# A change to a kernel

A Trainium2 kernel in raw Bass. Each change is traced through the code before it is run; then its result is given, and at the end why.

## The inputs

From the reference program:

~~~python
D_MODEL = 1024
BATCH = 1
SEQ = 512
DEPTH = 1
HEAD_DIM = 64
NSA_HEADS = D_MODEL // (2 * HEAD_DIM)
NSA_KV_GROUPS = max(1, NSA_HEADS // 4)
NSA_HPG = NSA_HEADS // NSA_KV_GROUPS
NSA_CMP_LEN = 32
NSA_CMP_STRIDE = 16
NSA_CMP_HID = 128
NSA_SEL_BLOCK = 64
NSA_SEL_TOP = 16
NSA_WINDOW = 512
NSA_Q_CHUNK = 64
MOBA_HEADS = D_MODEL // (2 * HEAD_DIM)
MOBA_BLOCK = 256
MOBA_TOP = 3
MOBA_Q_CHUNK = 32
N_EXPERTS = 32
TOP_K = 4
D_FF = 1024
SWIGLU_LIMIT = 7.0
SWIGLU_ALPHA = 1.702
MOE_BLOCK = 128
EPS = 1e-6
NEG = -1e30
FORCE_SCORE = 1e4
NSA_W = NSA_HEADS * HEAD_DIM
NSA_KV_W = NSA_KV_GROUPS * HEAD_DIM
MOBA_W = MOBA_HEADS * HEAD_DIM
MIX_W = NSA_W + MOBA_W
IN_WIDTHS = (NSA_W, NSA_KV_W, NSA_KV_W, NSA_KV_W, NSA_KV_W, NSA_KV_W, NSA_KV_W,
             3 * NSA_HEADS, MOBA_W, MOBA_W, MOBA_W)
IN_W = sum(IN_WIDTHS)
_gather_blocks = jax.vmap(jax.vmap(lambda blocks, idx: blocks[idx]))
MIX_WIDTH = D_MODEL
DA_HEADS = 4
DA_QK_DIM = 64
DA_V_DIM = 2 * DA_QK_DIM
def setup_inputs(seed=0):
    out = dict(first_inputs(seed))
    for name, value in second_inputs(seed + 1).items():
        if name != "x":
            out[name + "_2"] = value
    return out
def setup_inputs(seed=0):
    import zlib
    import numpy as np
    out = dict(_drawn_inputs(seed))
    spreads = {}
    factors = {'ada_b': 3.011,
     'ln1_g': 8.0,
     'ln2_g': 4.075,
     'nsa_q_gain': 8.0,
     'nsa_k_gain': 8.0,
     'nsa_cmp_pos': 3.671,
     'moba_q_gain': 8.0,
     'moba_k_gain': 8.0,
     'router_b': 4.09,
     'exp_b1': 8.0,
     'exp_b2': 8.0,
     'norm_w_2': 3.894,
     'q_norm_w_2': 8.0,
     'k_norm_w_2': 8.0,
     'lambda_q1_2': 8.0,
     'lambda_k1_2': 8.0,
     'lambda_q2_2': 5.86,
     'lambda_k2_2': 4.655,
     'subln_w_2': 8.0}
    for name, (base, spread) in spreads.items():
        noise = np.random.default_rng([zlib.crc32(name.encode()), seed]).standard_normal(out[name].shape)
        drawn = base * np.exp(spread * noise) if base else spread * noise
        out[name] = jnp.asarray(drawn.astype(out[name].dtype))
    for name, factor in factors.items():
        out[name] = (out[name] * factor).astype(out[name].dtype)
    return out
~~~

## The kernel

This version passes the check below. Parts that the changes do not touch are left out, as marked.

~~~python
from contextlib import ExitStack
import concourse.bass as bass
from concourse import mybir
F32 = mybir.dt.float32
I32 = mybir.dt.int32
U32 = mybir.dt.uint32
ALU = mybir.AluOpType
ACT = mybir.ActivationFunctionType
X = mybir.AxisListType.X
P = 128
S = 512
D = 1024
NT = S // P
ND = D // P
EPS = 1e-6
NEG = 1e30
HD = 64
# ... lines 18 to 20 left out
NEXP, TOPK, FF = 32, 4, 1024
CAP = 128
QUAD = 32
SLOTS = 12
SW = 256
FIRST_SLOT = 7
# ... lines 27 to 32 left out
def chunk_plan():
# ... lines 34 to 41 left out
    at, before = FIRST_SLOT, {}
    for name, part, n in plan:
        before[name, part] = at
        at += n
    moe = at
    assert moe % SLOTS == 0
    after = [("w_in_2", i, 1) for i in (4, 5, 0, 1, 2, 3, *range(6, 14))] + [("w_out_2", i, 1) for i in range(4)]
    at = moe + SLOTS * NEXP
    for name, part, n in after:
        before[name, part] = at
# ... lines 52 to 60 left out
    assert len(quads) == NEXP and n == NEXP
    return quads, ranks
def two_block_layer(nc, x, vec_rows_in, misc_in, ada_w, w_in, nsa_cmp_pos, nsa_cmp_w1, nsa_cmp_w2, w_out, router_w,
                    exp_w1, exp_b1, exp_w2, exp_b2, w_in_2, w_out_2, out):
    PLAN, AFTER, PLACE, MOE0 = chunk_plan()
    QUADS, RANK_AT = expert_places()
    ROWS_BY = [QUAD * sum(QUADS[:n]) for n in range(NEXP + 1)]
    PARTS, PUTS = {2: 1, 3: 2, 4: 2}, {2: 1, 3: 2, 4: 1}
    PARTS_BY = [sum(PARTS[q] for q in QUADS[:n]) for n in range(NEXP + 1)]
# ... lines 70 to 75 stand in the diff
        def sem(name):
            return ctx.enter_context(nc.semaphore(name))
        bank = [ctx.enter_context(nc.psum_tensor(f"bank{i}", [P, 512], F32)) for i in range(8)]
        ring = sb("ring", [P, SLOTS, 8, SW])
        ringf = ring[:, :, :, :].rearrange("p s k c -> p (s k c)")
        resT = sb("resT", [P, ND, S])
        hT = sb("hT", [P, ND, S])
        ident = sb("ident", [P, P])
        ones = sb("ones", [P, P])
# ... lines 85 to 89 left out
        mod = sb("mod", [P, 48])
# ... lines 91 to 108 left out
        omix = room(OM, [NT, D])
# ... lines 110 to 125 left out
        cmp_bias = room(6144, [2 * NT * 4, CMP_N])
        cmp_s = room(7168, [2 * NT * 4, CMP_N])
        cmp_pT = room(WK + 1024, [2, S])
        vc_diag = qkT[:, 6, :].rearrange("p (g c) -> p g c", g=2)
        ada_sum = (2 * [room(6144 + SW * n, [SW]) for n in range(8)] +
                   [omix[:, n // 2, 512 + SW * (n % 2):512 + SW * (n % 2 + 1)] for n in range(8)])
        ada_row = room(6144, [512])
        hid = room(OM + 1536, [4, CMP_N])
        hid4 = room(OM + 1664, [2, 4, CMP_N])
# ... lines 135 to 140 stand in the diff
        gate_part = room(OM + 3072, [S])
        kv_turned = [room(OM, [S]), room(OM + 512, [S])]
        nsa_gate = sb("nsa_gate", [P, NT, 24])
        xg = room(0, [D])
        xgT = [room(1024 + D * n, [ND, CAP]) for n in range(2)]
        actT = room(3072, [4, 8, QUAD])
        zeros = room(3072, [D])
        onehot = room(4096, [NT, CAP])
        route = room(4608, [NT, NEXP, 4])
# ... lines 150 to 159 left out
        ybuf = room(OM + 3072, [D])
        g_t, l_t, s_t, act_t = (room(BI + D * n, [4, SW]) for n in range(4))
# ... lines 162 to 169 left out
        y_rows = [room(at, [D]) for at in (0, D, 2 * D, BI)]
# ... lines 171 to 174 left out
        b2_keep = room(OM, [D], NEXP)
        h2_rows = room(BI, [NT, D])
# ... lines 177 to 219 left out
        junk = small[:, junk_c:junk_c + 1]
        row_ok = small[:, valid_c:valid_c + NT]
        a1, a2 = small[:, a1_c:a1_c + 8], small[:, a2_c:a2_c + 8]
        gain = small[:, g_c:g_c + 6]
        lam = small[:, lam_c:lam_c + 6]
        o_cell = small[:, o_c:o_c + 4]
        eps = small[:, eps_c:eps_c + 1]
        col32 = small[:, 62:63]
# ... lines 228 to 233 stand in the diff
        vec_in, x_in, gate_in = sem("vec_in"), sem("x_in"), sem("gate_in")
        gate_t, gate_ok = sem("gate_t"), sem("gate_ok")
        q_in = sem("q_in")
        rt_in, lam_in = sem("rt_in"), sem("lam_in")
        pool_c = sem("pool_c")
        consts = sem("consts")
        dv = sem("dv")
        ac = sem("ac")
# ... lines 242 to 244 left out
        mod_a, mod_ok = sem("mod_a"), sem("mod_ok")
# ... lines 246 to 253 left out
        c_in, c_pe, c_dv, c_ac = sem("c_in"), sem("c_pe"), sem("c_dv"), sem("c_ac")
# ... lines 255 to 257 left out
        class BlockSignals:
            def __init__(self, n):
# ... lines 260 to 263 left out
                self.rows, self.dst, self.y, self.y_ok, self.put, self.free = (
                    sem(n + w) for w in ("rows", "dst", "y", "y_ok", "put", "free"))
        main, over = BlockSignals("m_"), BlockSignals("o_")
        main.rows_in, main.lookup, main.place, main.source = xg, onehot, meta, src_i
        over.rows_in, over.lookup, over.place, over.source = over_xg, over_onehot, over_meta, over_src_i
        w1_used, w2_used = sem("w1_used"), sem("w2_used")
# ... lines 270 to 272 left out
        waited_sp, waited_pe, waited_dve, waited_pool = (sem("waited_" + n) for n in ("sp", "pe", "dve", "pool"))
        exp_ok, over_in = sem("exp_ok"), sem("over_in")
# ... lines 275 to 286 left out
        last_of, reads, by_pe, by_dve = {}, {}, 0, 0
        for name, part, _ in PLAN:
            dve_reads = name == "ada" and part not in ADA_PE
            by_dve, by_pe = by_dve + dve_reads, by_pe + (not dve_reads)
            reads[PLACE[name, part]] = -by_dve if dve_reads else by_pe
        USED0 = by_pe
        for name, part, _ in PLAN:
            last_of[PLACE[name, part]] = reads.get(PLACE[name, part] - SLOTS, 0)
# ... lines 295 to 301 stand in the diff
                eng.wait_ge(landed[slot(m)], 16 * fill_of(m))
        def chunk(name, part=0):
            return ring[:, slot(PLACE[name, part]), :, :]
        def t_job(name, part, col, dst, g=None, scale=None):
            return dict(kind="T", name=name, part=part, col=col, dst=dst,
                        how="norm" if g is not None else "plain", g=g, scale=scale)
        def v_job(name, part, col, width, i0, dst, how="plain"):
            return dict(kind="V", name=name, part=part, col=col, width=width, i0=i0, dst=dst, how=how,
# ... lines 310 to 312 left out
        nsa_jobs += [dict(kind="G", how="sigmoid", dst=nsa_gate[:, :, :], name=None, g=None, scale=None)]
# ... lines 314 to 347 left out
        def pe_project(pe, jobs, h0=None, after={}, half={}):
# ... lines 349 to 361 left out
            first = next(j for j in jobs if j["kind"] == "T")
            for j in jobs:
# ... lines 364 to 370 left out
                if j["kind"] == "T":
# ... lines 372 to 380 left out
                elif j["kind"] == "V":
# ... lines 382 to 405 left out
                if j["kind"] != "G":
# ... lines 407 to 415 left out
        def slots_read(pe, n=1):
            pe.matmul(bank[7][0:32, 510:512], ident[:, 0:32], ident[:, 0:2], start=True, stop=True,
                      skip_group_check=True).then_inc(slot_used, n)
        def job_z(j):
            z = z_bank(j)
            if j["kind"] == "T":
                return z[:, :]
            if j["kind"] == "V":
                return z[:, :].rearrange("p (n w) -> p n w", w=j["width"])
            return z[:, 0:96].rearrange("p (n w) -> p n w", w=24)
        def job_r(j):
            r = rr[j["r_at"] % 2]
            if j["kind"] == "T":
                return r
            if j["kind"] == "V":
# ... lines 431 to 451 left out
        def act_project(act, link, jobs, after={}):
            for j in jobs:
                if j["how"] in ("plain", "root"):
                    continue
                if j["kind"] == "G":
# ... lines 457 to 461 left out
                if j["how"] == "norm":
# ... lines 463 to 466 left out
                    link(act.activation(job_r(j), mean_bank(j)[:, :], ACT.Ln, bias=eps))
# ... lines 468 to 472 left out
        def dve_project(dve, link, jobs, after={}):
# ... lines 474 to 499 left out
        for br in range(2):
            for i, h in [(i, h) for t in range(4) for i in range(NT) for h in (t, t + 4)]:
                    half = HD * (h // 4)
                    nsa_steps.append(dict(
                        q=qkT[half:half + HD, h % 4, i * P:(i + 1) * P], k=qkT[half:half + HD, 4 + br, 0:P * (i + 1)],
                        v=lambda kt, br=br: vtok[:, kt, P * br:P * br + P], vw=HD, v0=half,
                        bias=bias8[:, h, S - P * (i + 1):S], blocks=i + 1,
                        over=nsa_gate[:, i, 3 * h + br + 1:3 * h + br + 2], dst=omix[:, i, HD * h:HD * h + HD], add=True))
        for i, h in [(i, h) for t in range(4) for i in range(NT) for h in (2 * t, 2 * t + 1)]:
                half = HD * (h % 2)
                moba_steps.append(dict(
                    q=qkT[half:half + HD, h // 2, i * P:(i + 1) * P], k=qkT[half:half + HD, 4 + h // 2, 0:P * (i + 1)],
                    v=lambda kt, h=h: vtok[:, kt, P * (h // 2):P * (h // 2) + P], vw=HD, v0=half,
                    bias=bias8[:, h, S - P * (i + 1):S], blocks=i + 1,
                    i=i, half=h % 2))
        for h in range(4):
            for i in range(NT):
                da_steps.append(dict(
# ... lines 518 to 520 left out
                    bias=bias4[:, h, 384 - P * i:384 - P * i + S], dst=omix[:, i, P * h:P * h + P]))
# ... lines 522 to 530 left out
        def pe_attend(pe, steps, banks_free=None):
# ... lines 532 to 538 left out
            def turn(st):
# ... lines 540 to 545 left out
                for b in range(st["blocks"]):
                    mm = pe.transpose(bank[3 + n % 3][:, b * P:(b + 1) * P], st["p"][:, b * P:(b + 1) * P],
                                      ident[:, :])
# ... lines 549 to 565 left out
        def act_attend(act, steps):
# ... lines 567 to 573 left out
            for m, st in enumerate(steps):
# ... lines 575 to 580 left out
                act.activation(st["p"][:, 0:w], st["p"][:, 0:w], ACT.Exp, scale=-1.0,
                               bias=mn[:, n % 4:n % 4 + 1], accum_out=ls[:, n % 4:n % 4 + 1]).then_inc(s_exp, 1)
# ... lines 583 to 605 left out
        def dve_attend(dve, link, steps, beside=False):
# ... lines 607 to 622 left out
            for m in range(len(steps) + 3):
                if m < len(steps):
# ... lines 625 to 629 left out
                    dve.tensor_tensor_reduce(out=st["p"][:, 0:w], in0=bank[n % 3][:, 0:w], in1=st["bias"],
# ... lines 631 to 638 left out
        def mixed_turned(pe, t):
            if t >= 2:
                pe.wait_ge(mixT_ok, t - 1)
            for i in range(NT):
                mm = pe.transpose(bank[6 + t % 2][:, i * P:(i + 1) * P], omix[:, i, t * P:(t + 1) * P], ident[:, :])
            mm.then_inc(mixT_t, 1)
        def pe_moba(pe):
# ... lines 646 to 650 left out
            def turn(st):
# ... lines 652 to 654 left out
                for b in range(st["blocks"]):
                    mm = pe.transpose(bank[4 + n % 2][:, b * P:(b + 1) * P], st["p"][:, b * P:(b + 1) * P], ident[:, :])
# ... lines 657 to 680 left out
        def act_moba(act):
# ... lines 682 to 691 left out
            for m, st in enumerate(moba_steps):
# ... lines 693 to 699 left out
                act.activation(st["p"][:, 0:w], st["p"][:, 0:w], ACT.Exp, scale=-1.0,
                               bias=mn[:, n % 4:n % 4 + 1], accum_out=ls[:, n % 4:n % 4 + 1]).then_inc(s_exp, 1)
# ... lines 702 to 705 left out
        def dve_moba(dve, link):
# ... lines 707 to 715 left out
            for m in range(len(moba_steps) + 2):
                if m < len(moba_steps):
# ... lines 718 to 726 left out
                    dve.tensor_tensor_reduce(out=st["p"][:, 0:w], in0=bank[n % 4][:, 0:w], in1=st["bias"],
# ... lines 728 to 741 left out
        def pe_da(pe):
            def turn(st):
# ... lines 744 to 747 left out
                for b in range(NT):
                    mm = pe.transpose(bank[7 - 7 * (n % 2)][:, b * P:(b + 1) * P], da_p[(n - O_MOBA) % 3][0][:, b * P:(b + 1) * P],
                                      ident[:, :])
# ... lines 751 to 766 left out
        def da_exps(act, j):
            for m in range(2):
# ... lines 769 to 772 left out
                act.activation(da_p[j % 3][m], da_p[j % 3][m], ACT.Exp, scale=-1.0,
                               bias=mn[:, n % 4:n % 4 + 1], accum_out=ls[:, n % 4:n % 4 + 1]).then_inc(s_exp, 1)
# ... lines 775 to 785 left out
        def da_minima(dve, j):
            if j >= 3:
                dve.wait_ge(t_done, O_MOBA + j - 2)
            for m in range(2):
                n = O_MOBA + 2 * j + m
                dve.wait_ge(s_done, n + 1)
                dve.tensor_tensor_reduce(out=da_p[j % 3][m], in0=bank[DA_BANK[n % 4]][:, :], in1=da_steps[j]["bias"],
# ... lines 793 to 817 left out
        def act_norm(act, link, r):
# ... lines 819 to 825 left out
            link(act.activation(rr[0], bank[0][:, :], ACT.Ln, scale=1.0 / D, bias=eps))
# ... lines 827 to 831 left out
        def dve_norm(dve, link, r, scale, done):
            dve.wait_ge(rstd_ok, r + 1)
            refine_root_of(dve, link, rr[0], bank[0][:, :], 1.0 / D, sq[0])
# ... lines 835 to 837 left out
        def act_shift(act, r, shift):
            for t in range(ND):
                act.wait_ge(hs_ok, ND * r + t + 1)
                act.activation(hT[:, t, :], hT[:, t, :], ACT.Identity, bias=shift[:, t:t + 1]).then_inc(h_ok, 1)
# ... lines 842 to 872 left out
        def turn_mixed(pe, t):
            if t >= 6:
                pe.wait_ge(mixT_ok, 4 + t - 3)
            for i in range(NT):
                mm = pe.transpose(bank[TURNED_BANK[t]][:, i * P:(i + 1) * P], omix[:, i, t * P:(t + 1) * P], ident[:, :])
            mm.then_inc(mixT_t, 1)
        def result_rows(pe, t):
# ... lines 880 to 882 left out
            for i in range(NT):
                mm = pe.transpose(bank[5 + t % 2][:, P * i:P * i + P], resT[:, t, i * P:(i + 1) * P], ident[:, :])
# ... lines 885 to 888 left out
        def dve_out(dve, r, scale, res0, after={}):
# ... lines 890 to 904 left out
        def _(sp):
            def rows(ap):
                return ap.rearrange("(k p) n -> p k n", p=P)
            def load(name, part, n, m):
                if n >= MOE0 + SLOTS * NEXP:
                    after = n - MOE0 - SLOTS * NEXP
                    if after < 8:
                        sp.wait_ge(w1_used, 8 * NEXP)
                    elif after < SLOTS - 1:
                        sp.wait_ge(w2_used, 3 * NEXP)
                    elif after < SLOTS:
                        sp.wait_ge(main.y, NEXP)
                    else:
                        sp.wait_ge(slot_used, USED0 + after - SLOTS + 1)
                elif n - SLOTS >= FIRST_SLOT:
                    if last_of[n] < 0:
                        sp.wait_ge(ada_read, -last_of[n])
                    else:
                        sp.wait_ge(slot_used, last_of[n])
                dst = ring[:, slot(n), :, :]
                if name == "ada" and part in ADA_PE:
                    k, c0 = 2 * (part % 4), D * (1 - part // 4)
                    sp.dma_start(dst.rearrange("p k c -> p (k c)").rearrange("p (k c) -> p k c", k=2),
                                 rows(ada_w[0])[:, k:k + 2, c0:c0 + D]).then_inc(landed[slot(n)], 16)
                elif name == "ada":
                    sp.dma_start(dst, rows(ada_w[0])[:, :, SW * part:SW * (part + 1)]).then_inc(landed[slot(n)], 16)
                elif name == "q_nsa":
                    for t in range(2):
                        for g in range(2):
                            c0 = HD * (2 * part + t + 4 * g)
                            sp.dma_start(dst[:, :, P * t + HD * g:P * t + HD * (g + 1)], rows(w_in[0])[:, :, c0:c0 + HD])\
                              .then_inc(landed[slot(n)] if (t, g) == (1, 1) else q_in, 16)
                elif name == "cmp_w1":
                    sp.dma_start(dst.rearrange("p k c -> p (k c)").rearrange("p (m h) -> p m h", h=P),
                                 nsa_cmp_w1[0, part].rearrange("(m q) h -> q m h", q=P)).then_inc(landed[slot(n)], 16)
                else:
                    src, c0 = {"kv_cmp": (w_in, 512), "kv_slc": (w_in, 768), "kv_win": (w_in, 1024),
                               "q_moba": (w_in, 1304), "k_moba": (w_in, 1816), "v_moba": (w_in, 2328),
                               "w_out": (w_out, 0), "w_in_2": (w_in_2, 0), "w_out_2": (w_out_2, 0)}[name]
                    c0 += SW * part
# ... lines 945 to 972 stand in the diff
                  .then_inc(b1_in, 16)
            def general_path():
                sp.wait_ge(r_dv, 1)
                extra = sp.value_load(extra_i[0:1, 0:1], min_val=0, max_val=31)
                with sp.If(extra > 0):
                    with sp.Fori(0, extra) as o:
                        sp.wait_ge(w1_used, 8 * (GENERAL_AT + 1))
                        sp.wait_ge(main.y, GENERAL_AT)
# ... lines 981 to 989 stand in the diff
            sp.wait_ge(order_ok, 1)
            for n in range(1, NEXP):
# ... lines 992 to 1000 stand in the diff
            second_rows_of(e_last, NEXP - 1)
            sp.wait_ge(w1_used, 8 * NEXP)
            sp.wait_ge(main.at_ok, NEXP)
            sp.wait_ge(main.free, NEXP - 1)
            for i in range(NT):
                sp.dma_start(y_rows[i], y_dram[P * i:P * (i + 1), :]).then_inc(y_in[i], 16)
            for name, part, m in AFTER:
                load(name, part, PLACE[name, part], m)
        @block.gpsimd
        def _(pool):
# ... lines 1011 to 1016 left out
            link(pool.memset(ident[:, :], 0.0))
            pool.affine_select(out=ident[:, :], in_=ident[:, :], compare_op=ALU.not_equal, fill=1.0, base=0,
# ... lines 1019 to 1023 left out
            for c in range(4):
                rows = slice(32 * c, 32 * (c + 1))
                link(pool.tensor_copy(fold[rows, :], ident[rows, rows]))
# ... lines 1027 to 1083 left out
            def fetch(sg, n, quads):
                rows = QUAD * quads
                pool.wait_ge(sg.src, n)
                pool.sem_inc(waited_pool, 1)
                pool.indirect_dma_start(sg.rows_in[0:rows, :], None, h2_dram,
                                        bass.IndirectOffsetOnAxis(sg.source[0:rows, 0:1], 0),
# ... lines 1090 to 1092 left out
            def put_rows(sg, to, limit, index, rows):
                pool.sem_inc(waited_pool, 1)
                pool.indirect_dma_start(to, bass.IndirectOffsetOnAxis(index, 0), rows, None, bounds_check=limit,
# ... lines 1096 to 1136 left out
        def _(act):
# ... lines 1138 to 1147 left out
            act.dma_start(cw2[:, :, :], nsa_cmp_w2[0].rearrange("k p n -> p k n")).then_inc(c_in, 16)
# ... lines 1149 to 1157 left out
            link(act.activation(row_root, row_sum, ACT.Ln, scale=1.0 / D, bias=eps))
            act.activation(row_root, row_root, ACT.Exp, scale=-0.5).then_inc(rstd_ok, 1)
            act.wait_ge(mod_ok, 1)
            act_shift(act, 0, mod[:, 0:8])
# ... lines 1162 to 1164 left out
            def key_roots():
                act.preload_act_table_set("natural_log_exp_and_others")
                act.wait_ge(c_dv, C_SQ)
                link(act.activation(cs[0:CMP_N, 0, 0:2], cs[0:CMP_N, 1, 0:2], ACT.Ln, bias=eps[0:CMP_N, :], scale=1.0 / HD))
# ... lines 1169 to 1171 left out
                    act.wait_ge(c_dv, C_S + g)
                    act.activation(cmp_s[:, 16 * g:16 * g + 16, :], cmp_s[:, 16 * g:16 * g + 16, :], ACT.Exp, scale=-1.0)\
                        .then_inc(c_ac, 1)
            act_project(act, link, nsa_jobs, {4: gelu_exp, 6: key_roots, 7: cmp_exp})
            for g in range(2):
                act.wait_ge(c_pe, 6 + g)
                act.activation(cmp_pT[:, g, :], bank[5 + g][:, :], ACT.Copy).then_inc(c_ac, 1)
            act_attend(act, nsa_steps)
            act_project(act, link, moba_jobs)
# ... lines 1181 to 1188 stand in the diff
                    act.wait_ge(sum_ok, ND + t - 3)
                if t == ND - 1:
                    act.wait_ge(sum_ok, ND + t)
                    act.activation(sq_part, bank[0][:, :], ACT.Copy).then_inc(part_ok, 1)
                act.activation(sq4[t % 4], resT[:, t, :], ACT.Square).then_inc(sq_ok, 1)
            act.wait_ge(sum_ok, 2 * ND)
            link(act.activation(row_root, bank[1][:, 0:NT], ACT.Ln, scale=1.0 / (32 * D), bias=eps))
            act.activation(row_root, row_root, ACT.Exp, scale=-0.5).then_inc(rstd_ok, 1)
            act.wait_ge(hs_ok, 2 * ND)
            for i in range(NT):
# ... lines 1199 to 1205 left out
                if i == 1:
                    act.wait_ge(lg_ok, 1)
                    for j in range(NT):
                        act.activation(gates[:, j, :], lg[:, j, :], ACT.Exp, bias=m8[:, j, 7:8]).then_inc(r_ac, 1)
            act.wait_ge(r_pe, 5)
            act.activation(posmT, bank[3][0:NEXP, :], ACT.Copy).then_inc(turned_ok, 1)
            def rows_in(sg, n, to, quads):
                rows = QUAD * quads
                for a in range(2):
                    act.wait_ge(sg.xt, n + (a + 1))
# ... lines 1216 to 1222 stand in the diff
                act.activation(s_t[:, 0:quads, :], g_t[:, 0:quads, :], ACT.Sigmoid, scale=ALPHA).then_inc(sg.sig, 1)
            PIECES = {2: [(0, 512, 0)], 3: [(0, 512, 0), (512, SW, 1)], 4: [(0, 512, 0), (512, 512, 0)]}
            def rows_done(sg, n, gate, quads):
                act.wait_ge(sg.dst, n)
                act.wait_ge(sg.y, n)
# ... lines 1228 to 1234 stand in the diff
                with act.If(extra > 0):
                    with act.Fori(0, extra) as o:
                        act.wait_ge(main.free, GENERAL_AT)
                        rows_in(over, o * 2, over_xgT, 4)
                        gates_of(over, o + 1, 4)
                        rows_done(over, o + 1, over_meta_r, 4)
                        act.wait_ge(over.free, o + 2)
            rows_in(main, 0, xgT[0], QUADS[0])
            for n in range(NEXP + 1):
                if n + 1 < NEXP:
                    rows_in(main, 2 * (n + 1), xgT[(n + 1) % 2], QUADS[n + 1])
# ... lines 1246 to 1268 left out
            act.activation(lgam[:, 4, :], lgam[:, 2, :], ACT.Ln, bias=ones[:, 0:1]).then_inc(g_ac, 1)
# ... lines 1270 to 1272 left out
            link(act.activation(row_root, bank[6][:, 0:NT], ACT.Ln, scale=1.0 / (32 * D), bias=eps))
# ... lines 1274 to 1281 left out
            def inverse_roots(n):
                act.wait_ge(rt_f, n + 1)
                link(act.activation(ms[:, :], ms[:, :], ACT.Ln, scale=1.0 / P, bias=eps))
# ... lines 1285 to 1311 left out
        def _(pe):
            pe.wait_ge(vec_in, 2 * 16)
            pe.wait_ge(consts, 2)
            pe.transpose(bank[0][:, 0:86], vec_rows, ident[0:86, 0:86])
            for kv in range(2):
                mm = pe.transpose(bank[0][:, 96 + 16 * kv:96 + 16 * (kv + 1)], pos_rows[:, P * kv:P * kv + P],
                                  ident[0:CMP_L // 2, 0:CMP_L // 2])
# ... lines 1319 to 1327 left out
            def modulate_rows(ch):
# ... lines 1329 to 1336 left out
                mm.then_inc(slot_used, 1)
            def modulate_turned(a):
                pe.wait_ge(ada_sb, a + 1)
                for j in range(2):
                    mm = pe.transpose(bank[4][:, SW * a + P * j:SW * a + P * (j + 1)],
                                      ada_row[:, SW * a + P * j:SW * a + P * (j + 1)], ident[:, :])
                mm.then_inc(ada_t, 1)
            pe.wait_ge(x_in, 16)
            for t in range(ND):
                if t >= 4:
                    pe.wait_ge(xt_ok, t - 3)
                for i in range(NT):
                    mm = pe.transpose(bank[t % 4][:, i * P:(i + 1) * P], x_rows[:, i, t * P:(t + 1) * P], ident[:, :])
                mm.then_inc(xt_t, 1)
            pe.wait_ge(silu_ok, 1)
            for ch in range(EARLY):
# ... lines 1353 to 1355 left out
                if ch == 5:
                    pe.wait_ge(xt_ok, ND)
                    pe.wait_ge(sum_ok, ND - 1)
                    for i in range(NT):
                        mm = pe.matmul(bank[3][:, i * P:(i + 1) * P], row_root[:, i:i + 1].to_broadcast([P, P]),
                                       ident[:, :], start=True, stop=True)
                    mm.then_inc(sum_ok, 1)
            modulate_turned(1)
            def hidden_layer():
                pe.wait_ge(c_dv, C_LAID)
                for kv in range(2):
# ... lines 1367 to 1371 left out
                    mm.then_inc(slot_used, 1)
                pe.matmul(bank[7][:, 510:512], ident[:, :], ident[:, 0:2], start=True, stop=True).then_inc(c_pe, 1)
            def keys_values():
                pe.wait_ge(c_dv, C_HID)
                pe.wait_ge(c_in, 16)
# ... lines 1377 to 1382 left out
            def keys_turned():
                pe.wait_ge(c_dv, C_KN)
                pe.transpose(bank[5][:, 0:CMP_N], kc_n[:, :], ident[0:CMP_N, 0:CMP_N]).then_inc(c_pe, 1)
# ... lines 1386 to 1397 left out
            for g in range(2):
                pe.wait_ge(c_dv, C_P + g)
                for i in range(NT):
                    n = 4 * (NT * g + i)
                    mm = pe.transpose(bank[5 + g][:, P * i:P * i + P], cmp_s[:, n:n + 4, :].rearrange("p h n -> p (h n)"),
                                      ident[:, :])
# ... lines 1404 to 1434 left out
            def rows_turned(i):
                for a in range(2):
# ... lines 1437 to 1439 left out
                    for k in range(4):
                        mm = pe.transpose(bank[2 + n % 4][:, P * k:P * k + P], resT[:, 4 * a + k, i * P:(i + 1) * P],
                                          ident[:, :])
# ... lines 1443 to 1457 left out
            def indices(sg, n, route_at, quads):
                rows = QUAD * quads
                pe.wait_ge(sg.hot, n)
                for i in range(NT):
                    mm = pe.matmul(bank[4][0:rows, 0:4], sg.lookup[:, i, 0:rows], route_at[:, i, :], start=(i == 0),
                                   stop=(i == NT - 1))
                mm.then_inc(sg.idx, 1)
            def spread(sg, n, quads):
                rows, cols = QUAD * quads, 8 if quads == 3 else 4
                pe.wait_ge(sg.meta, n)
                pe.matmul(bank[4][:, 16:16 + cols], ident[:, :] if quads == 4 else repl[0:rows, :],
                          sg.place[0:rows, 0:cols], start=True, stop=True).then_inc(sg.rows, 1)
            def turn_rows(sg, n, quads, halves=range(2)):
                rows = QUAD * quads
# ... lines 1472 to 1479 stand in the diff
                    wait_slot(k)
                    w = ring[:, k, :, :].rearrange("p a b -> p (a b)").rearrange("p (h n) -> p h n", h=2)
                    for g in range(quads):
                        for c in range(4):
                            mm = pe.matmul(bank[g][QUAD * c:QUAD * (c + 1), :].rearrange("p (h n) -> p h n", h=2),
                                           rowsT[:, k, QUAD * g:QUAD * (g + 1)], w[:, :, SW * c:SW * (c + 1)],
                                           start=(k == 0), stop=(k == ND - 1))
                    if used:
                        mm.then_inc(w1_used, 1)
# ... lines 1489 to 1494 left out
            def second_layer(sg, rowsT, quads, wait_slot, used):
                for q in range(4):
                    wait_slot(8 + q)
                    for j in range(2):
                        w = ring[:, 8 + q, 4 * j:4 * j + 4, :].rearrange("p a b -> p (a b)")
                        for b, c, g, col, width in SECOND[quads]:
                            mm = pe.matmul(bank[b][QUAD * c:QUAD * (c + 1), 0:width], rowsT[:, g, 2 * q + j, :],
                                           w[:, col:col + width], start=(q == 0 and j == 0), stop=(q == 3 and j == 1))
# ... lines 1503 to 1509 stand in the diff
            for i in range(NT):
                pe.transpose(bank[2][0:NEXP, i * P:(i + 1) * P], gates[:, i, :], ident[:, :])
            for i in range(NT):
                mm = pe.transpose(bank[3][0:NEXP, i * P:(i + 1) * P], posm[:, i, :], ident[:, :])
            mm.then_inc(r_pe, 1)
            pe.wait_ge(gT_ok, 1)
            pe.wait_ge(turned_ok, 1)
            pe.wait_ge(perm_ok, 1)
# ... lines 1518 to 1529 left out
            def general_path():
                pe.wait_ge(r_dv, 1)
                extra = pe.value_load(extra_i[0:1, 0:1], min_val=0, max_val=31)
                with pe.If(extra > 0):
                    with pe.Fori(0, extra) as o:
                        pe.wait_ge(main.u_in, GENERAL_AT + 1)
                        pe.wait_ge(main.xt_ok, 2 * (GENERAL_AT + 2))
                        pe.wait_ge(main.y_ok, PARTS_BY[GENERAL_AT])
                        pe.wait_ge(b2_ok, ND)
                        indices(over, o + 1, route_o, 4)
# ... lines 1540 to 1554 stand in the diff
                    if k == 3:
                        if n >= 2:
                            pe.wait_ge(main.y_ok, PARTS_BY[n - 1])
                        if n + 1 < NEXP:
                            if n == 0:
                                pe.wait_ge(main.dst, 1)
                                pe.wait_ge(main.meta, 2)
                            spread(main, n + 2, QUADS[n + 1])
                    if k == 4 and n + 2 < NEXP:
# ... lines 1564 to 1590 left out
            for t in range(4):
                for h in range(2):
                    rows = slice(HD * h, HD * (h + 1))
                    pe.matmul(bank[4 * h + t][:, :], y_last[rows, P * t:P * (t + 1)], hot_last[rows, :], start=True,
# ... lines 1595 to 1597 left out
            for t in range(ND):
                for i in range(NT):
                    mm = pe.matmul(bank[t][:, i * P:(i + 1) * P], y_rows[i][:, P * t:P * (t + 1)], ident[:, :], start=False,
# ... lines 1601 to 1613 left out
            def roots_in_rows():
                pe.wait_ge(rstd_ok, 4)
                for i in range(NT):
                    mm = pe.matmul(bank[3][:, i * P:(i + 1) * P], row_root[:, i:i + 1].to_broadcast([P, P]), ident[:, :],
# ... lines 1618 to 1663 left out
        def _(dve):
# ... lines 1665 to 1676 left out
            dve.tensor_copy(posT[:, :, :], bank[0][:, 96:96 + CMP_L].rearrange("p (k l) -> p k l", k=2))
# ... lines 1678 to 1685 left out
            def early_sums(a):
                dve.wait_ge(slot_used, 4 * (a + 1))
                dve.tensor_copy(ada_row[:, SW * a:SW * (a + 1)], bank[6 + a][:, 0:SW]).then_inc(ada_sb, 1)
            def early_mod(a, at):
                dve.wait_ge(ada_t, a + 1)
                z = bank[4][:, SW * a:SW * (a + 1)].rearrange("p (j c r) -> p c j r", j=2, c=4)[:, :, :, 0]
                return dve.tensor_tensor(mod[:, at:at + ND].rearrange("p (c j) -> p c j", j=2), z,
# ... lines 1693 to 1700 left out
            link(dve.scalar_tensor_tensor(out=row_tmp, in0=row_sum, scalar=EPS * D, in1=row_tmp, op0=ALU.add, op1=ALU.mult))
            link(dve.tensor_scalar(row_tmp, row_tmp, -0.5 / D, 1.5, ALU.mult, ALU.add))
# ... lines 1703 to 1705 left out
            link(dve.scalar_tensor_tensor(out=a1, in0=mod[:, 8:16], scalar=1.0, in1=vecs[:, 48:56],
# ... lines 1707 to 1710 left out
            for t in range(ND):
# ... lines 1712 to 1715 left out
                if t == 2:
                    early_mod(1, 0).then_inc(mod_ok, 1)
            def lay_out():
                dve.wait_ge(turned, 4 * 16)
                for kv in range(2):
# ... lines 1721 to 1728 left out
                    for g in range(2):
                        ins = dve.tensor_copy(cmp_in[kv][:, :, CMP_N * (g + 1) - 1:CMP_N * (g + 1)],
                                              posT[:, kv, :].rearrange("p (l a) -> p l a", a=1))
# ... lines 1732 to 1805 left out
                for m in range(first, min(first + PARTS_A_JOB, len(ADA_DVE) * ND)):
                    modulate_part(dve, m)
            dve_project(dve, link, moba_jobs,
                        {j["at"]: lambda n=n: some_parts(EARLY_DVE * ND + O_NSA + PARTS_A_JOB * n) for n, j in enumerate(moba_jobs)})
            dve.wait_ge(mod_a, len(MOD_AFTER))
            link(dve.tensor_tensor(mod[:, 16:48], bank[5][:, 16:48], vecs[:, 16:48], ALU.add))
            dve.scalar_tensor_tensor(out=a2, in0=mod[:, 32:40], scalar=1.0, in1=vecs[:, 56:64],
                                     op0=ALU.add, op1=ALU.mult).then_inc(mod_ok, 1)
# ... lines 1814 to 1820 stand in the diff
            def router_parts():
                dve.wait_ge(lam_in, 16)
                dve.wait_ge(r_pe, 1)
                dve.tensor_tensor(shift_lg, bank[1][:, P:P + NEXP], rb_row, ALU.add)
                dve.wait_ge(r_pe, 2)
                dve.tensor_copy(lgT, bank[6][:, :]).then_inc(lgT_ok, 1)
            dve_out(dve, 0, mod[:, 16:24], 0, {1: router_weights, ND - 2: router_parts})
            dve.wait_ge(rstd_ok, 2)
            link(dve.tensor_tensor(row_tmp, row_root, row_root, ALU.mult))
            link(dve.scalar_tensor_tensor(out=row_tmp, in0=bank[1][:, 0:NT], scalar=EPS * 32 * D, in1=row_tmp,
                                          op0=ALU.add, op1=ALU.mult))
            link(dve.tensor_scalar(row_tmp, row_tmp, -0.5 / (32 * D), 1.5, ALU.mult, ALU.add))
# ... lines 1833 to 1881 left out
            def who(sg, base, at, rows):
                dve.tensor_tensor(sg.lookup[:, :, 0:rows], bc(base.unsqueeze(1), [P, NT, rows]), bc(at, [P, NT, rows]),
                                  ALU.is_equal).then_inc(sg.hot, 1)
            def who_at(n):
                rows = QUAD * QUADS[n]
                who(main, iota_c[:, 0:rows], posp[:, :, n:n + 1], rows)
            def sources(sg, n, rows):
# ... lines 1889 to 1891 left out
                dve.tensor_scalar(sg.source[0:rows, :], bank[4][0:rows, 0:1], float(S), None, ALU.add).then_inc(sg.src, 1)
                if rows == 3 * QUAD:
                    ins = dve.tensor_tensor(sg.place[0:rows, :].rearrange("p (g c) -> p g c", g=2),
                                            bc(bank[4][0:rows, 0:4].unsqueeze(1), [rows, 2, 4]), part_of[0:rows, :, :],
                                            ALU.mult)
                else:
                    ins = dve.tensor_copy(sg.place[0:rows, 0:4], bank[4][0:rows, 0:4])
                ins.then_inc(sg.meta, 1)
            def targets(sg, n, to, dst, quads):
                dve.wait_ge(sg.rows, n)
# ... lines 1902 to 1908 left out
            def biases(sg, e):
                settle(sg, dve.tensor_copy(b1_one.unsqueeze(2), b1T[:, :, bass.ds(e, 1)]))
# ... lines 1911 to 1953 left out
            dve.tensor_copy(repl[0:HD, :].rearrange("p (h t) -> p h t", h=2),
                            bc(ident[0:HD, 0:HD].unsqueeze(1), [HD, 2, HD]))
            link(dve.tensor_copy(repl[HD:HD + QUAD, :].rearrange("p (h t) -> p h t", h=4),
                                 bc(ident[HD:HD + QUAD, HD:HD + QUAD].unsqueeze(1), [QUAD, 4, QUAD])))
# ... lines 1958 to 1981 left out
            def general_path():
                extra = dve.value_load(extra_i[0:1, 0:1], min_val=0, max_val=31)
                with dve.If(extra > 0):
                    with dve.Fori(0, extra) as o:
# ... lines 1986 to 2013 left out
                        at = dve.value_load(pos_i[0:1, 0:1], min_val=0, max_val=NEXP - 1)
                        of = dve.value_load(exp_i[0:1, 0:1], min_val=0, max_val=NEXP - 1)
                        biases(over, of)
                        dve.tensor_copy(route_o[:, :, :], route[:, :, bass.ds(at, 1), :].rearrange("p i e c -> p i (e c)"))
                        dve.drain()
                        for i in range(NT):
                            ins = dve.tensor_scalar(over.lookup[:, i, :], iota_b[:, :], posp[:, i, bass.ds(at, 1)], None,
                                                    ALU.is_equal)
# ... lines 2022 to 2028 stand in the diff
            for n in range(NEXP):
                if n == 0:
                    e = 0
                else:
                    e = dve.value_load(order_i[0:1, n:n + 1], min_val=0, max_val=NEXP - 1)
                biases(main, e)
                if n + 2 < NEXP:
                    dve.wait_ge(main.idx, n + 3)
# ... lines 2037 to 2042 left out
                if n in B2_AT:
                    t = n - B2_AT[0]
                    dve.wait_ge(b2_t, t + 1)
                    dve.scalar_tensor_tensor(out=resT[:, t, :], in0=bank[7][:, :], scalar=mod[:, 40 + t:41 + t],
                                             in1=resT[:, t, :], op0=ALU.mult, op1=ALU.add).then_inc(b2_ok, 1)
                dve.wait_ge(w1_used, 8 * (n + 1))
# ... lines 2049 to 2058 left out
            for t in range(ND):
                dve.wait_ge(y_used, t + 1)
                dve.scalar_tensor_tensor(out=resT[:, t, :], in0=bank[t][:, :], scalar=mod[:, 40 + t:41 + t],
# ... lines 2062 to 2091 left out
            link(dve.scalar_tensor_tensor(out=row_tmp, in0=bank[6][:, 0:NT], scalar=EPS * 32 * D, in1=row_tmp,
                                          op0=ALU.add, op1=ALU.mult))
            link(dve.tensor_scalar(row_tmp, row_tmp, -0.5 / (32 * D), 1.5, ALU.mult, ALU.add))
# ... lines 2095 to 2151 left out
_INS = ["x", "vec_rows", "misc", "ada_w", "w_in", "nsa_cmp_pos", "nsa_cmp_w1", "nsa_cmp_w2", "w_out", "router_w",
        "exp_w1", "exp_b1", "exp_w2", "exp_b2", "w_in_2", "w_out_2"]
def packed(inputs):
    import numpy as _np
    rows = [_np.asarray(inputs[n]).reshape(-1, P) for n in ("ada_b", "ln1_g", "ln2_g", "norm_w_2", "c")]
    for n in ("nsa_q_gain", "nsa_k_gain", "moba_q_gain", "moba_k_gain", "q_norm_w_2", "k_norm_w_2"):
        gain = _np.asarray(inputs[n])
        rows.append(_np.concatenate([gain, gain], axis=1))
    flat = [_np.asarray(inputs[n]) for n in ("lambda_q1_2", "lambda_k1_2", "lambda_q2_2", "lambda_k2_2", "subln_w_2",
                                             "ret_decay_fwd_2", "ret_decay_bwd_2", "router_b")]
    return {**inputs, "vec_rows": _np.concatenate(rows, axis=0), "misc": _np.concatenate(flat, axis=1)}
def kernel(**inputs):
# ... lines 2164 to 2169 left out
    for name in _INS:
        a = _np.ascontiguousarray(inputs[name])
        arrays[f"in_{name}_dram"] = a
        args.append(nc.dram_tensor(f"in_{name}_dram", a.shape, mybir.dt.from_np(a.dtype), kind="ExternalInput").ap())
    args.append(nc.dram_tensor("out_0_dram", (1, S, D), F32, kind="ExternalOutput").ap())
# ... lines 2175 to 2177 left out
~~~

## The check

Each version is built for the chip and then run in the instruction-level simulator with its race detector on. The run must end, and the outputs must be finite and agree with the reference within bounds. A version can fail by a data race, a semaphore race, a deadlock, NaN or inf, wrong values, a read of memory that it has not written, or a refusal by the build. The simulator fills memory that was never written with NaN and refuses most reads of bytes that still belong to an earlier tile.

## Change 1, to the kernel above

~~~diff
--- before.py
+++ after.py
@@ -70,6 +70,7 @@
     PUTS_BY = [sum(PUTS[q] for q in QUADS[:n]) for n in range(NEXP + 1)]
     h2_dram = nc.dram_tensor("h2_rows", (S, D), F32, kind="Internal").ap()
     y_dram = nc.dram_tensor("expert_sums", (S, D), F32, kind="Internal").ap()
+    mod_dram = nc.dram_tensor("second_mod", (2, D), F32, kind="Internal").ap()
     with ExitStack() as ctx:
         def sb(name, shape, dt=F32):
             return ctx.enter_context(nc.sbuf_tensor(name, shape, dt))
@@ -135,6 +136,7 @@
         hid_t = room(OM + 1920, [4, CMP_N])
         posT = sb("posT", [P, 2, CMP_L // 2])
         cw2 = sb("cw2", [P, 2, HD])
+        mod_pairs = posT[:, :, 0:ND]
         kcT = room(OM + 2560, [CMP_N])
         kc_n = room(OM + 2560 + CMP_N, [P], CMP_N)
         gate_w, gate_all, gate_pad = room(OM + 2048, [8, 24]), room(OM + 2048, [200]), room(OM + 2240, [8])
@@ -228,6 +230,7 @@
         da_over = small[:, 44:48]
         row_sum, row_root, row_tmp = (small[:, 50 + NT * n:50 + NT * (n + 1)] for n in range(3))
         landed = [sem(f"landed{s}") for s in range(SLOTS)]
+        pair_in = landed[0:SLOTS:2]
         ada_read, ada_done = sem("ada_read"), sem("ada_done")
         ada_sb, ada_t = sem("ada_sb"), sem("ada_t")
         slot_used = sem("slot_used")
@@ -295,7 +298,8 @@
         def slot(n):
             return n % SLOTS
         def fill_of(n):
-            return (n - slot(n)) // SLOTS + (0 if slot(n) < FIRST_SLOT else 1)
+            experts = NEXP if n >= MOE0 + SLOTS * NEXP and slot(n) % 2 else 0
+            return (n - slot(n)) // SLOTS + (0 if slot(n) < FIRST_SLOT else 1) - experts
         def arrived(eng, name, part=0, slots=1):
             n = PLACE[name, part]
             for m in range(n, n + slots):
@@ -945,28 +949,27 @@
                     sp.dma_start(dst, rows(src[0])[:, :, c0:c0 + SW]).then_inc(landed[slot(n)], 16)
             for name, part, m in PLAN:
                 load(name, part, PLACE[name, part], m)
-            w1_rows = exp_w1[0].rearrange("e (k p) n -> p k e n", p=P)
-            w2_rows = exp_w2[0].rearrange("e (p q j) n -> p q e j n", p=P, j=2)
+            w1_rows = exp_w1[0].rearrange("e (m p r) n -> p m e r n", p=P, r=2)
+            w2_rows = exp_w2[0].rearrange("e (p q j) n -> p q e j n", p=P, j=4)
             b1_cols = exp_b1[0].rearrange("e (h c n) -> c e h n", h=2, c=4)
-            def first_rows(e, k, signal):
-                sp.dma_start(ring[:, k, :, :].rearrange("p a b -> p (a b)"),
-                             w1_rows[:, k, bass.ds(e, 1), :].rearrange("p e n -> p (e n)")).then_inc(signal, 16)
+            def first_rows(e, m, signal):
+                sp.dma_start(ring[:, 2 * m:2 * m + 2, :, :].rearrange("p s a b -> p (s a b)"),
+                             w1_rows[:, m, bass.ds(e, 1), :, :].rearrange("p e r n -> p (e r n)")).then_inc(signal, 16)
             def second_rows(e, q, signal):
-                sp.dma_start(ring[:, 8 + q, :, :].rearrange("p a b -> p (a b)"),
+                sp.dma_start(ring[:, 8 + 2 * q:10 + 2 * q, :, :].rearrange("p s a b -> p (s a b)"),
                              w2_rows[:, q, bass.ds(e, 1), :, :].rearrange("p e j n -> p (e j n)")).then_inc(signal, 16)
             def second_rows_of(e, n):
-                for q in range(3):
-                    sp.wait_ge(w2_used, 3 * (n - 1) + q + 1)
-                    second_rows(e, q, landed[8 + q])
+                sp.wait_ge(w2_used, 3 * (n - 1) + 2)
+                second_rows(e, 0, pair_in[4])
                 sp.wait_ge(main.y, n)
-                second_rows(e, 3, landed[11])
+                second_rows(e, 1, pair_in[5])
             sp.wait_ge(ada_read, len(ADA_DVE))
             sp.wait_ge(slot_used, USED0 - 4)
-            for k in range(8):
-                first_rows(0, k, landed[k])
-            for q in range(4):
-                sp.wait_ge(slot_used, USED0 - 3 + q)
-                second_rows(0, q, landed[8 + q])
+            for m in range(4):
+                first_rows(0, m, pair_in[m])
+            for q in range(2):
+                sp.wait_ge(slot_used, USED0 - 2 + 2 * q)
+                second_rows(0, q, pair_in[4 + q])
             sp.wait_ge(o_acc, O_MOBA)
             for c in range(4):
                 sp.dma_start(b1_rows[QUAD * c:QUAD * (c + 1), :].rearrange("p (h n) -> p h n", h=2), b1_cols[c])\
@@ -981,9 +984,9 @@
                         sp.wait_ge(exp_ok, o + 1)
                         sp.sem_inc(waited_sp, 1)
                         e = sp.value_load(exp_i[0:1, 0:1], min_val=0, max_val=NEXP - 1)
-                        for k in range(8):
-                            first_rows(e, k, over_in)
-                        for q in range(4):
+                        for m in range(4):
+                            first_rows(e, m, over_in)
+                        for q in range(2):
                             second_rows(e, q, over_in)
                         sp.wait_ge(over.free, o + 2)
                         sp.sem_inc(waited_sp, 1)
@@ -992,9 +995,9 @@
                 if n == GENERAL_AT + 1:
                     general_path()
                 e = sp.value_load(order_i[0:1, n:n + 1], min_val=0, max_val=NEXP - 1)
-                for k in range(8):
-                    sp.wait_ge(w1_used, 8 * (n - 1) + k + 1)
-                    first_rows(e, k, landed[k])
+                for m in range(4):
+                    sp.wait_ge(w1_used, 8 * (n - 1) + 2 * m + 2)
+                    first_rows(e, m, pair_in[m])
                 if n >= 2:
                     second_rows_of(e_last, n - 1)
                 e_last = e
@@ -1181,8 +1184,15 @@
             act_moba(act)
             act.wait_ge(mixT_ok, 4)
             act.wait_ge(o_done, O_MOBA)
+            act.wait_ge(mod_ok, 2)
+            act.dma_start(mod_dram[0].rearrange("(t p) -> p t", p=P), a2).then_inc(rt_in, 16)
+            act.dma_start(mod_dram[1].rearrange("(t p) -> p t", p=P), mod[:, 24:32]).then_inc(rt_in, 16)
+            act.wait_ge(rt_in, 32)
             act.dma_start(rw[:, :, :], router_w[0].rearrange("(k p) n -> p k n", p=P)).then_inc(rt_in, 16)
             act.dma_start(b2_keep, exp_b2[0]).then_inc(rt_in, 16)
+            for v in range(2):
+                act.dma_start(mod_pairs[:, v, :].rearrange("p (m r) -> p m r", r=2),
+                              mod_dram[v].rearrange("(m p r) -> p m r", p=P, r=2)).then_inc(c_in, 16)
             for t in range(ND):
                 act.wait_ge(res_ok, t + 1)
                 if t >= 4:
@@ -1216,7 +1226,7 @@
                     for k in range(4):
                         t = 4 * a + k
                         ins = act.activation(to[:, t, 0:rows], bank[6 + a][:, rows * k:rows * (k + 1)], ACT.Identity,
-                                             scale=a2[:, t:t + 1], bias=mod[:, 24 + t:25 + t])
+                                             scale=mod_pairs[:, 0, t:t + 1], bias=mod_pairs[:, 1, t:t + 1])
                     ins.then_inc(sg.xt_ok, 1)
             def gates_of(sg, n, quads):
                 act.wait_ge(sg.g, n)
@@ -1228,7 +1238,7 @@
                 for at, width, g in PIECES[quads]:
                     act.activation(ybuf[:, at:at + width], bank[4 + at // 512][:, at % 512:at % 512 + width], ACT.Copy,
                                    scale=gate[:, g, 2:3]).then_inc(sg.y_ok, 1)
-            act.wait_ge(mod_ok, 2)
+            act.wait_ge(c_in, 48)
             def general_path():
                 act.wait_ge(r_dv, 1)
                 extra = act.value_load(extra_i[0:1, 0:1], min_val=0, max_val=31)
@@ -1472,8 +1482,9 @@
                 pe.wait_ge(sg.got, n)
                 for a in halves:
                     for k in range(4):
-                        mm = pe.transpose(bank[6 + a][:, rows * k:rows * (k + 1)],
-                                          sg.rows_in[0:rows, P * (4 * a + k):P * (4 * a + k + 1)], ident[0:rows, 0:rows])
+                        d0 = P * (4 * a + k - k % 2) + k % 2
+                        mm = pe.transpose(bank[6 + a][:, rows * k:rows * (k + 1)], sg.rows_in[0:rows, d0:d0 + 2 * P - 1:2],
+                                          ident[0:rows, 0:rows])
                     mm.then_inc(sg.xt, 1)
             def first_layer(sg, rowsT, quads, wait_slot, used, between=lambda k: None):
                 for k in range(ND):
@@ -1503,7 +1514,6 @@
                     if used and q < 3:
                         mm.then_inc(w2_used, 1)
                 mm.then_inc(sg.y, 1)
-            FILLS = [fill_of(MOE0 + s) for s in range(SLOTS)]
             pe.wait_ge(h2_ok, 2 * NT)
             indices(main, 1, route[:, :, 0, :], QUADS[0])
             pe.wait_ge(sel_ok, 2)
@@ -1540,15 +1550,16 @@
                         spread(over, o + 1, 4)
                         turn_rows(over, o * 16 + 16, 4)
                         pe.wait_ge(over.xt_ok, o * 2 + 2)
-                        pe.wait_ge(over_in, o * (16 * SLOTS) + 16 * SLOTS)
+                        pe.wait_ge(over_in, o * (8 * SLOTS) + 8 * SLOTS)
                         first_layer(over, over_xgT, 4, lambda s: None, False)
                         pe.wait_ge(over.at_ok, o + 1)
                         pe.wait_ge(over.dst, o + 1)
                         second_layer(over, over_actT, 4, lambda s: None, False)
                         pe.wait_ge(over.y_ok, o * PARTS[4] + PARTS[4])
+            FILLS = [fill_of(MOE0 + s) for s in range(SLOTS)]
             for n in range(NEXP + 1):
                 def wait_slot(s):
-                    pe.wait_ge(landed[s], 16 * ((n if s < 8 else n - 1) + FILLS[s]))
+                    pe.wait_ge(pair_in[s // 2], 16 * ((n if s < 8 else n - 1) + FILLS[s - s % 2]))
                 def between(k):
                     if k == 2 and n - 1 in B2_AT:
                         pe.wait_ge(b2_ok, n - B2_AT[0])
@@ -1814,7 +1825,7 @@
             dve.wait_ge(mod_ok, 2)
             dve_moba(dve, link)
             def router_weights():
-                dve.wait_ge(rt_in, 32)
+                dve.wait_ge(rt_in, 64)
                 dve.tensor_tensor(rw_s, rw, bc(a2.unsqueeze(2), [P, ND, NEXP]), ALU.mult).then_inc(rw_ok, 1)
                 link(dve.tensor_tensor(rw_p, rw, bc(mod[:, 24:32].unsqueeze(2), [P, ND, NEXP]), ALU.mult))
                 dve.tensor_reduce(rw_sum, rw_p.rearrange("p k n -> p n k"), X, ALU.add).then_inc(rw_ok, 1)
@@ -2022,7 +2033,7 @@
                         ins.then_inc(over.hot, 1)
                         sources(over, o + 1, CAP)
                         targets(over, o + 1, over_meta_r, over_dst, 4)
-                        dve.wait_ge(over_in, o * (16 * SLOTS) + 16 * SLOTS)
+                        dve.wait_ge(over_in, o * (8 * SLOTS) + 8 * SLOTS)
                         dve.wait_ge(over.u, o + 1)
                         swiglu(over, o + 1, 4)
                         turn_hidden(over, o + 1, 4, over_actT)
~~~

### Trace

**Step 1. The hunks.**
- New DRAM tensor `mod_dram` [2, 1024].
- `mod_pairs` is laid over `posT[:, :, 0:8]`.
- `pair_in` is the list landed[0], [2], [4], [6], [8], [10].
- `fill_of` subtracts 32 for odd slots after the experts.
- SP: expert weights load as slot pairs, four for w1 and two for w2. The row layout, `w1_used`, `w2_used` and `slot_used` thresholds change.
- `general_path`: six DMAs on `over_in` instead of twelve.
- ACT: waits `mod_ok` 2, stores a2 and mod[:, 24:32] to DRAM on `rt_in`, waits 32, and loads them back into `mod_pairs` on `c_in`.
- `rows_in`: scale and bias come from `mod_pairs`; the wait is now `c_in` 48.
- `turn_rows`: stride-2 columns.
- PE: `FILLS` moves, `wait_slot` uses `pair_in`, and `over_in` waits are 8*SLOTS.
- DVE: `rt_in` 64 and `over_in` 8*SLOTS.

**Step 2. Do the w1 rows still meet the matching x rows?** "(m p r)" with p=128, r=2 gives m=4. Partition p of slot 2m+r holds row 256m+2p+r, 2048 values wide, and one slot is 8*256 = 2048 values. Two slots are 4096, the same as `(e r n)`. In `turn_rows`, a=0, k=0 gives d0=0, columns 0, 2, …, 254. For k=1, d0=1, columns 1, …, 255. For a=1, k=3, d0 = 128*6+1 = 769 and the stop is 1024, so 128 columns end at 1023. Chunk t=2m+r therefore has column 256m+r+2p on partition p, equal to the weight row. Each slice has exactly 128 entries and stays in the row buffer.

**Step 3. Do scale and bias follow that permutation?** The store "(t p) -> p t" puts a2[p, t] at 128t+p, the natural feature number. The load "(m p r) -> p m r" puts feature 256m+2p+r at `mod_pairs`[p, v, 2m+r]. `rows_in` uses column t = 4a+k, the same chunk. v=0 is a2 and v=1 is the shift. The router keeps natural a2 with natural `rw`, so it is untouched.

**Step 4. w2.** The old row was 8p+2q'+j'. The new row is 8p+4q+j, j from 0 to 3. In the flattened pair, j falls in slot 8+2q+j//2 at half j%2. With q'=2q+j//2 and j'=j%2, this is the old placement. `second_layer` still reads `ring[:, 8 + q, 4 * j:4 * j + 4, :]` correctly.

**Step 5. Are both slots of a pair free before it is overwritten?** First expert: `ada_read` and `slot_used` USED0-4 cover slots 0..7, as before. For w2, q=0 waits USED0-2, which includes the old thresholds for slots 8 and 9 (USED0-3, USED0-2). q=1 waits USED0, covering 10 and 11. For n=1, m=0 waits `w1_used` 2, after k=0 and k=1 of expert 0; m=3 waits 8. For n=31, m=3 waits 248. `second_rows_of(e, n)` waits 3(n-1)+2, so q=0 and q=1 of expert n-1 are read; for n=1 that is 2. The second pair waits `main.y` n, which follows all four q. Engine-attached increments on the matmuls make these completion signals.

**Step 6. Can the coarser waits close a cycle?** The last w1 wait was 8(n-1)+8 and still is. The last w2 wait was `main.y` n and still is. PE needs slots 0 and 1 of expert n, which need only k=0 and 1 of expert n-1 finished, and those lie earlier in PE order. Slots 8 and 9 of expert n-1 need the second layer of expert n-2, also earlier. No cycle forms.

**Step 7. Fill counts.** MOE0 is a multiple of 12; let B = MOE0/12. FILLS is B for s<7 and B+1 for s≥7. Slot 7 is the awkward one: `FILLS[s - s%2]` reads FILLS[6]=B, and landed[6] is indeed the signal of its pair. Slots 9 and 11 take FILLS[8] and FILLS[10], B+1. At n=0, slot 0 waits 16B; at n=1, slot 8 waits 16(B+1); at n=32, slot 8 waits 16(B+32). landed[8] gets one increment for expert 0, thirty in the loop (arguments 1..30) and one from the final call, thirty-two in all.

**Step 8. AFTER chunks.** An odd slot 1 has landed[1] at B-1 fills before the experts and none during them. Its next fill is B, and `fill_of` gives B+32-32 = B. Slot 7 gives B+1, again the next fill. Even slots keep B+32. `FILLS` itself uses n below MOE0+384, so nothing is subtracted there. Its later position still precedes the loop defining `wait_slot`; the printed overflow path passes `lambda s: None`.

**Step 9. The overflow path.** Four plus two DMAs add 96 = 8*12 per trip. Trip o waits 96o+96 on both PE and DVE. The next trip's loads follow `over.free`, so no foreign increment fills the count.

**Step 10. Is the DRAM round trip ordered?** `mod_ok` 2 follows the linked write of mod[:, 16:48] and the completion of a2. ACT waits it, then sends two stores, 32 on `rt_in`, and waits 32 before any other `rt_in` DMA is issued. That wait can only be met by both complete stores. The Trainium skill's page "DMA: Bandwidth & Descriptors" states that a DMA reading what another wrote must wait its full completion semaphore; the wait of 32 does this before the loads. `rw` and `b2_keep` bring `rt_in` to 64, which DVE awaits. DVE made `mod_ok` 2 before `dve_moba`, so the ACT wait cannot block it.

**Step 11. `c_in` and `posT`.** `cw2` gives 16 and the two loads give 48. Could PE's `c_in` 16 race with the later increments? That wait belongs to the compressed-key work, and ACT is past `o_done` and `mixT_ok` 4 when it issues the loads, both downstream of it. `posT` is [P, 2, 16], so 0:8 fits; its printed reads are in `lay_out`, likewise earlier. Other `posT` readers would be in left-out lines. The new wait `c_in` 48 stands before the first `rows_in`.

**Step 12. Operand legality.** The scale and bias are [P, 1] fp32 in SBUF. The transpose input steps 8 bytes along the free axis with partitions in dim 0. The store to DRAM has a last-dim stride of 128 elements; the same page describes such a form as one descriptor per element, slow but workable. That is 1024 elements, 64 or so per engine, far below 65,535. Whether the builder demands permission for this stride is not printed.

**Step 13. Weighing.** No fault was met. The riskiest new access is `rows_in` reading `mod_pairs`, closed by `act.wait_ge(c_in, 48)` with `act.wait_ge(rt_in, 32)` before the loads. The remaining doubt is the element-strided store at build time and unseen users of `posT` or `c_in`. The forecast is a pass.

Verdict before the run: it passes the check (chance of passing: 82 in 100).

### Result

The version was refused by the build.

~~~text
ValueError: Your last dimension for second_mod ap.ap=[[1, 128], [128, 8]] isn't contiguous! This results in O(n) DMAs for 1 element each. Fix or silence with `dma_start(..., allow_slow_non_contiguous=True)` or `with nc.allow_non_contiguous_dma(reason=...)`, which add [1, 1] padding
  line 2186, in kernel: two_block_layer(nc, *args)
  line 1139, in two_block_layer: @block.scalar
  line 1188, in _: act.dma_start(mod_dram[0].rearrange("(t p) -> p t", p=P), a2).then_inc(rt_in, 16)
~~~

## Trying a fix

The message names the first store into `mod_dram`, of `a2`. Its DRAM side, "(t p) -> p t", is [[1, 128], [128, 8]]: the last dimension takes 8 elements, 128 apart, so each element is a transfer of its own. Change 1 added this line and the same form for `mod[:, 24:32]`; step 12 saw the stride and left the refusal open. A repair that does not permit the slow stride must keep both sides contiguous in the last dimension and still deliver feature 256m+2p+r. Storing "(p t)" puts feature 128t+p at 8p+t. Partition p < 64 then needs addresses 16p+8r+2m, and partition 64+p needs the same addresses plus one. Rows of 16, started one element later for the upper half, put both at column 8r+2m. Merely permitting the slow stride would silence the check.

~~~diff
--- before.py
+++ after.py
@@ -137,5 +137,5 @@
         posT = sb("posT", [P, 2, CMP_L // 2])
         cw2 = sb("cw2", [P, 2, HD])
-        mod_pairs = posT[:, :, 0:ND]
+        mod_pairs = posT[:, :, :]
         kcT = room(OM + 2560, [CMP_N])
         kc_n = room(OM + 2560 + CMP_N, [P], CMP_N)
@@ -1186,12 +1186,12 @@
             act.wait_ge(o_done, O_MOBA)
             act.wait_ge(mod_ok, 2)
-            act.dma_start(mod_dram[0].rearrange("(t p) -> p t", p=P), a2).then_inc(rt_in, 16)
-            act.dma_start(mod_dram[1].rearrange("(t p) -> p t", p=P), mod[:, 24:32]).then_inc(rt_in, 16)
+            act.dma_start(mod_dram[0].rearrange("(p t) -> p t", p=P), a2).then_inc(rt_in, 16)
+            act.dma_start(mod_dram[1].rearrange("(p t) -> p t", p=P), mod[:, 24:32]).then_inc(rt_in, 16)
             act.wait_ge(rt_in, 32)
             act.dma_start(rw[:, :, :], router_w[0].rearrange("(k p) n -> p k n", p=P)).then_inc(rt_in, 16)
             act.dma_start(b2_keep, exp_b2[0]).then_inc(rt_in, 16)
-            for v in range(2):
-                act.dma_start(mod_pairs[:, v, :].rearrange("p (m r) -> p m r", r=2),
-                              mod_dram[v].rearrange("(m p r) -> p m r", p=P, r=2)).then_inc(c_in, 16)
+            for h in range(2):
+                act.dma_start(mod_pairs[HD * h:HD * (h + 1), :, 0:2 * ND - h],
+                              mod_dram.rearrange("v (p c) -> p v c", p=HD)[:, :, h:2 * ND]).then_inc(c_in, 16)
             for t in range(ND):
                 act.wait_ge(res_ok, t + 1)
@@ -1226,6 +1226,7 @@
                     for k in range(4):
                         t = 4 * a + k
+                        at = t + (ND - 1) * (k % 2)
                         ins = act.activation(to[:, t, 0:rows], bank[6 + a][:, rows * k:rows * (k + 1)], ACT.Identity,
-                                             scale=mod_pairs[:, 0, t:t + 1], bias=mod_pairs[:, 1, t:t + 1])
+                                             scale=mod_pairs[:, 0, at:at + 1], bias=mod_pairs[:, 1, at:at + 1])
                     ins.then_inc(sg.xt_ok, 1)
             def gates_of(sg, n, quads):
~~~

Stores now have runs of 8 elements, loads runs of 16 and 15. The lower load fills partitions 0 to 63 and the upper one 64 to 127; columns used reach only 14. For t = 2m+r, `at` is 2m+8r. Two loads still bring `c_in` to 48, and `rt_in` 32 still precedes them. The loads now cover nearly all of `posT`, so a late reader in a left-out line is a risk, as is another fault hidden behind the refusal. Chance of passing: 83 in 100.

The patched version passed the check.

The run confirms that the contiguous stores pass the build and that the outputs agree with the reference; the patched version was not run on a chip. The patch cures the fault for the check and adds no wait. It gives up the t order inside `mod_pairs`, which now fills the width of `posT`, so `rows_in` needs its own column `at`. Both stores were mended; no run tested any one hunk alone.

## Why change 1 failed

The build's rule, as the message puts it for this raw Bass kernel, concerns the access pattern: the last dimension of a `dma_start` must be contiguous unless the call or its context permits otherwise. No semaphore or byte order enters. The store to `mod_dram[1]` broke the same rule, though the build stopped before it. Before the change `rows_in` read `a2` and `mod` straight from SBUF, so neither store existed.

On a chip. The build refuses this version, so no program exists and nothing reaches a chip.

The trace in hindsight. Step 12 went wrong. It reached the exact line, called the form "slow but workable", and left "Whether the builder demands permission for this stride is not printed" as a doubt. Legality was inferred from a descriptor count far below 65,535, which is a different limit. Step 13 named this doubt and still forecast a pass.

Step 8 has a small slip: "Even slots keep B+32" holds for the next fill of the even slots 0 to 6, while slots 8 and 10 have B+33 because `fill_of` adds 1 from `FIRST_SLOT` on. That agrees with their landed counts and changes nothing.

The recounts of 32 fills for `landed[8]`, 96 per trip on `over_in` and 64 on `rt_in` hold. The patched version bears out in the simulator the slot pairing, the weight and row permutation of steps 2 and 4, and the waits of the main path. The load layout of step 3 is right by its arithmetic, but the patch replaced it. Whether the run entered the overflow path of step 9 is not shown.

To carry over. For each new `dma_start` in raw Bass with a rearranged or sliced DRAM side, write out the [step, count] list: a last dimension with a step above 1 and several elements is refused at build unless the call or its context allows it. A small descriptor count does not lift that refusal.
